# A change to a kernel

A Trainium2 kernel in Tile. Each change is traced through the code before it is run; then its result is given, and at the end why.

## The inputs

From the reference program:

~~~python
D_MODEL = 1024
BATCH = 1
SEQ = 1024
DEPTH = 1
DEC_BATCH = 8
DEC_SEQ = 4
PAST_LEN = 8192
PAGE_SIZE = 128
D_A = D_MODEL
HEAD_A = 64
N_HEADS_A = D_A // HEAD_A
DECAY_LORA = 64
ICLR_LORA = 64
GATE_LORA = 128
RWKV_COLS = 3 * D_A + DECAY_LORA + ICLR_LORA + GATE_LORA
GN_EPS = HEAD_A * 1e-5
D_LRU = D_MODEL
LRU_BLOCKS = 16
LRU_BS = D_LRU // LRU_BLOCKS
CONV_W = 4
LRU_C = 8.0
N_IN = RWKV_COLS + 2 * D_LRU + 2 * D_MODEL
D_FF = ((8 * D_MODEL // 3 + 255) // 256) * 256
ALPHA = (2.0 * DEPTH) ** 0.25
BETA = (8.0 * DEPTH) ** -0.25
LN_EPS = 1e-5
kernel_name = "rwkv7_rglru_gated_hybrid_step"
~~~

The reference program's inputs, by name, type and shape:

~~~text
x_prompt: float32 [1, 1024, 1024]
x_sample: float32 [8, 4, 1024]
state_shift: float32 [1, 8, 1024]
state_wkv: float32 [1, 8, 16, 64, 64]
state_conv: float32 [1, 8, 3, 1024]
state_lru: float32 [1, 8, 1024]
w_in: float32 [1, 1024, 7424]
tmix_mu: float32 [1, 3328]
w0: float32 [1, 1024]
w2_decay: float32 [1, 64, 1024]
a0: float32 [1, 1024]
a2_iclr: float32 [1, 64, 1024]
g2_gate: float32 [1, 128, 1024]
k_k: float32 [1, 1024]
k_a: float32 [1, 1024]
r_k: float32 [1, 16, 64]
lnx_g: float32 [1, 1024]
lnx_b: float32 [1, 1024]
conv_w: float32 [1, 4, 1024]
conv_b: float32 [1, 1024]
lru_wa: float32 [1, 16, 64, 64]
lru_ba: float32 [1, 16, 64]
lru_wi: float32 [1, 16, 64, 64]
lru_bi: float32 [1, 16, 64]
lru_lambda: float32 [1, 1024]
w_o: float32 [1, 1024, 1024]
ln1_g: float32 [1, 1024]
ln1_b: float32 [1, 1024]
w_ffn_gate: float32 [1, 1024, 2816]
w_ffn_up: float32 [1, 1024, 2816]
w_ffn_down: float32 [1, 2816, 1024]
ln2_g: float32 [1, 1024]
ln2_b: float32 [1, 1024]
~~~

## The kernel

This version passes the check below. Parts that the changes do not touch are left out, as marked.

~~~python
import math
from contextlib import ExitStack
import concourse.bass as bass
import concourse.tile as tile
from concourse import mybir
from concourse._compat import with_exitstack
F32 = mybir.dt.float32
F32R = mybir.dt.float32r
I32 = mybir.dt.int32
AF = mybir.ActivationFunctionType
OP = mybir.AluOpType
AX = mybir.AxisListType.X
PSUM = bass.MemoryType.PSUM
DRAM = bass.MemoryType.DRAM
ALPHA = 2.0 ** 0.25
GN_EPS = 64e-5
LN_EPS = 1e-5
DMA_OUT_IN = 7.0
DECAY_SCALE = -0.5 * math.exp(-0.5)
SH, SO, ZO, PO, W = 20, 28, 60, 64, 576
J_R, J_K, J_V, J_LW, J_LG, J_XB, J_GB, J_GA, J_GATEB = 0, 8, 16, 24, 25, 26, 34, 42, 50
(V_W0, V_A0, V_KK, V_KA, V_RK, V_LXG, V_LXB, V_CW0, V_CW1, V_CW2, V_CW3, V_CB, V_BA, V_BI,
 V_LAM, V_L1G, V_L1B) = range(17)
(D_W0H, D_A0H, D_KKH, D_NKK, D_KAH, D_KAQ, D_BAH, D_BIH, D_SP4, D_NSP4) = range(10)
C_ID, C_MP, C_SCAN, C_MS, C_MX, C_MB, C_SEL, C_BONES, C_N = 0, 128, 256, 768, 832, 1344, 1352, 1354, 1482
class Free:
    def __init__(self, tiles):
        self.free = list(tiles)
    def get(self):
        return self.free.pop(0)
    def put(self, *ts):
        self.free.extend(ts)
class Task:
    def __init__(self, gen, prio, ready):
        self.gen, self.prio, self.ready = gen, prio, ready
        self.base = ready
        self.pe = 0.0
class Ticker:
    BACKLOG = 1.0
    def __init__(self):
        self.tasks = []
        self.t = {"PE": 0.0, "ACT": 0.0, "DVE": 0.0}
        self.main = self.cur = Task(None, 0, 0.0)
        self.flags = set()
    def op(self, e, cost):
        c = self.cur
        at = max(self.t[e], c.base, 0.0 if e == "PE" else c.pe)
        if c is self.main and e != "PE":
            at = max(at, self.t["PE"])
        self.t[e] = at + cost
        if e == "PE":
            c.pe = self.t[e] + 0.1
        c.ready = max(c.ready, self.t[e] + 0.08)
    def add(self, gen, prio=1):
        self.tasks.append(Task(gen, prio, self.t["PE"]))
        self.tasks.sort(key=lambda x: x.prio)
    def tick(self):
        ran = False
        prev = self.cur
        for task in list(self.tasks):
            now = self.t["PE"]
            if task.ready > now + 0.1:
                continue
            if task.prio > 0 and max(self.t["ACT"], self.t["DVE"]) > now + self.BACKLOG:
                continue
            self.cur = task
# ... lines 67 to 76 left out
    def idle(self):
        if not self.tick() and self.tasks:
            self.t["PE"] = max(self.t["PE"] + 0.1, min(x.ready for x in self.tasks))
        else:
            self.t["PE"] += 0.05
    def wait(self, *names):
        n = 0
        while not all(x in self.flags for x in names):
            self.idle()
            n += 1
            assert n < 100000, names
    def drain(self):
        n = 0
        while self.tasks:
            self.idle()
            n += 1
            assert n < 100000
@with_exitstack
def tile_hybrid_step(ctx: ExitStack, tc: tile.TileContext, I, O):
    nc = tc.nc
    act, dve, pe, pool, sp = nc.scalar, nc.vector, nc.tensor, nc.gpsimd, nc.sync
    ctx.enter_context(tc.manual_schedule())
    keep = ctx.enter_context(tc.tile_pool(name="keep", bufs=1))
    dram = ctx.enter_context(tc.tile_pool(name="dram", bufs=1, space=DRAM))
    psp = ctx.enter_context(tc.tile_pool(name="psp", bufs=1, space=PSUM))
    banks = [psp.tile([128, 512], F32, name=f"bank{i}") for i in range(8)]
    mgd = dram.tile([8, 128, 1056], F32, name="mgd")
    def size(ap):
        n = 1
        for d in ap.shape[1:]:
            n *= d
        return n
    def A(out, in_, func=AF.Copy, scale=1.0, bias=0.0):
        aps = (not isinstance(scale, float)) + (not isinstance(bias, float))
        tk.op("ACT", 0.093 * (1 + aps) + size(out) / 1200.0)
        return act.activation(out, in_, func, bias=bias, scale=scale)
    def dcost(out, fast=False):
        tk.op("DVE", 0.07 + size(out) / (1920.0 if fast else 960.0))
    def TT(out, a, b, op):
        dcost(out)
        return dve.tensor_tensor(out, a, b, op=op)
    def STT(out, a, s, b, op0, op1):
        dcost(out)
        return dve.scalar_tensor_tensor(out, a, s, b, op0=op0, op1=op1)
    def TS(out, a, s0, s1=None, op0=OP.mult, op1=None):
        dcost(out, True)
        if op1 is None:
            return dve.tensor_scalar(out, a, s0, None, op0=op0)
        return dve.tensor_scalar(out, a, s0, s1, op0=op0, op1=op1)
    def TC(out, a):
        dcost(out)
        return dve.tensor_copy(out, a)
    def RED(out, a):
        dcost(a)
        return dve.tensor_reduce(out, a, op=OP.add, axis=AX)
    def SCAN(out, a, b, init):
        dcost(out)
        return dve.tensor_tensor_scan(out, a, b, init, op0=OP.mult, op1=OP.add)
    def MM(out, lhsT, rhs, start, stop, **kw):
        m, n = lhsT.shape[1], size(rhs)
        tk.op("PE", max(n, 0.8 * m) / 2400.0 if lhsT.dtype == F32R else 4 * max(m, n) / 2400.0)
        return pe.matmul(out, lhsT, rhs, start=start, stop=stop, **kw)
    def TR(out, in_, idn):
        tk.op("PE", 0.107)
        return pe.transpose(out, in_, idn)
    tk = Ticker()
    tick, F = tk.tick, tk.flags
    cst = keep.tile([128, C_N], F32, name="cst")
    sp.dma_start(cst, I["cst"])
    ident = cst[:, C_ID:C_ID + 128]
    class Weights:
        def __init__(self, p, srcs, nraw=2, nsplit=2):
            self.srcs = srcs
            self.raw = [p.tile([128, 8, 128], F32, name=f"wraw{i}") for i in range(nraw)]
            self.h = [p.tile([128, 8, 128], F32R, name=f"wh{i}") for i in range(nsplit)]
            self.l = [p.tile([128, 8, 128], F32R, name=f"wl{i}") for i in range(nsplit)]
            self.nl = 0
            self.parts = 0
            self.fill(0)
        def fill(self, upto):
            while self.nl < len(self.srcs) and self.nl < upto + len(self.raw):
                src, nk = self.srcs[self.nl]
                pool.dma_start(self.raw[self.nl % len(self.raw)][:, :nk], src)
                self.nl += 1
        PARTS = 2
        def split_part(self):
# ... lines 163 to 171 left out
            TT(l, raw, h.bitcast(F32), OP.subtract)
            self.ready = tk.t["DVE"]
            self.parts += 1
            if self.parts % self.PARTS == 0:
                self.fill(self.parts // self.PARTS)
        def get(self, j):
            while self.parts < self.PARTS * (j + 1):
                self.split_part()
            tk.t["PE"] = max(tk.t["PE"], self.ready)
            return self.h[j % len(self.h)], self.l[j % len(self.l)]
        def ahead(self, j, done):
            part = self.parts - self.PARTS * (j + 1)
            if part < self.PARTS and done >= (part + 0.5) / (self.PARTS + 1):
                self.split_part()
    with ExitStack() as zctx:
        zp = zctx.enter_context(tc.tile_pool(name="z", bufs=1))
        def T(name, shape, dt=F32):
            return zp.tile(shape, dt, name=name)
# ... lines 190 to 192 left out
            for pr in range(4):
                for j in (J_R, J_K, J_V, J_XB, J_GB, J_GA, J_GATEB):
                    order += [j + 2 * pr, j + 2 * pr + 1]
        wst = Weights(zp, [(I["win"][j], 8) for j in order])
        mu = T("mu", [128, 26])
        omu = T("omu", [128, 26])
        vec = T("vec", [128, 17, 8])
        dv = T("dv", [128, 10, 8])
        sp.dma_start(mu, I["mu"])
        sp.dma_start(vec, I["vecs"])
        xh = T("xh", [128, 8, 556], F32R)
        xl = T("xl", [128, 8, 556], F32R)
        temps = Free([T(f"t{i}", [128, W]) for i in range(8)])
        def load_x(p):
            src, c0 = (I["xA"], 0) if p == 0 else (I["xB"], 44)
            for k in range(8):
                t = temps.get()
                sp.dma_start(t[:, c0:556], src[:, k])
                A(xh[:, k, c0:556], t[:, c0:556])
                TT(xl[:, k, c0:556], t[:, c0:556], xh[:, k, c0:556].bitcast(F32), OP.subtract)
                temps.put(t)
        load_x(0)
        def derive():
            TS(omu, mu, -1.0, 1.0, op0=OP.mult, op1=OP.add)
            for d, v, s, b in ((D_W0H, V_W0, 0.5, 0.0), (D_A0H, V_A0, 0.5, 0.0), (D_KKH, V_KK, 0.5, 0.0),
# ... lines 218 to 220 left out
            lam = vec[:, V_LAM]
            s0, s1, s2, s3 = [T(f"sm{i}", [128, 8]) for i in range(4)]
            TS(s0, lam, -1.0, None, op0=OP.mult)
            TT(s0, s0, lam, OP.min)
            A(s1, s0, AF.Exp)
            TS(s0, s1, 2.0, None, op0=OP.add)
            dve.reciprocal(s2, s0)
            TT(s0, s1, s2, OP.mult)
            TT(s1, s0, s0, OP.mult)
            TS(s2, s1, 1.0 / 17, 1.0 / 15, op0=OP.mult, op1=OP.add)
            for n in (13, 11, 9, 7, 5, 3, 1):
                TT(s2, s2, s1, OP.mult)
                TS(s2, s2, 1.0 / n, None, op0=OP.add)
            TT(s2, s2, s0, OP.mult)
            TS(s3, lam, -1.0, 0.0, op0=OP.mult, op1=OP.max)
            TS(s2, s2, 2.0, None, op0=OP.mult)
            TT(s2, s2, s3, OP.add)
            TS(dv[:, D_SP4], s2, 4.0, None, op0=OP.mult)
            TS(dv[:, D_NSP4], s2, -4.0, None, op0=OP.mult)
        derive()
        def V(v, q):
            return vec[:, v, q:q + 1]
        def D(d, q):
            return dv[:, d, q:q + 1]
        zrs = Free([T(f"zr{i}", [128, W]) for i in range(2)])
        zlast = T("zlast", [128, 26])
        wa = T("wa", [128, W])
        sgs = [T(f"sg{i}", [128, W]) for i in range(2)]
        rz, kz = T("rz", [128, 2, W]), T("kz", [128, 2, W])
        vzs = [T(f"vz{i}", [128, 2, W]) for i in range(1)]
        rkk = T("rkk", [128, 2, W])
        ge, ta = T("ge", [128, 2, W]), T("ta", [128, 2, W])
        pp = T("pp", [128, 8 * 65 + 40])
        arm = T("arm", [128, 2, 8, 2, 2, 64])
        bk = T("bk", [128, 2, 8, 2, 64])
        rb = T("rb", [128, 2, 8, 64])
        nz = T("nz", [128, 2, 8, 64])
        tdv = T("tdv", [128, 2, 8, 32])
        pc = T("pc", [128, 2, 8])
        pcs = T("pcs", [128, 2, 8])
        bn, bt = T("bn", [128, 32, 32]), T("bt", [128, 32, 32])
        btmp = T("btmp", [128, 256])
        n2 = T("n2", [128, 32])
        sus = [T(f"su{i}", [128, 2, 2, 2, 64]) for i in range(3)]
        xss = [T(f"xs{i}", [128, 2, 64]) for i in range(1)]
        sps = [T(f"sp{i}", [128, 2, 64]) for i in range(1)]
        bkh = [T(f"bkh{i}", [128, 2, 2, 64]) for i in range(2)]
        bkt = [T(f"bkt{i}", [128, 2, 128]) for i in range(2)]
        ybs = Free([T(f"yb{i}", [128, 8, 64]) for i in range(2)])
        y1s = Free([T(f"y1_{i}", [128, 2, 256]) for i in range(2)])
        gss = Free([T(f"gs{i}", [128, 3, 8]) for i in range(4)])
        sst = T("sst", [128, 8, 64])
        xcar, hcar = T("xcar", [128, 8, 3]), T("hcar", [128, 8])
        las = [T(f"la{i}", [128, 2, 2, 128]) for i in range(2)]
        lws = [T(f"lw{i}", [128, 2, 2, 128]) for i in range(2)]
        ars, bks = T("ars", [128, 2, 2, 32]), T("bks", [128, 2, 2, 32])
        scs = T("scs", [128, 2, 64])
        zs = T("zs", [128, 2, 32])
        s0t = T("s0t", [128, 2, 8, 64])
        arx = T("arx", [128, 8, 64])
        v4 = T("v4", [128, 4, 32])
        bks2 = T("bks2", [128, 2, 64])
        bkts = T("bkts", [128, 64])
        uvs = T("uvs", [128, 64])
        xsm = T("xsm", [128, 64])
        ysm = T("ysm", [128, 2, 64])
        h0s = T("h0s", [128, 8, 8])
        scrN = dram.tile([68, 1024], F32, name="scrN")
        scrZ = dram.tile([68, 1024], F32, name="scrZ")
        scrT = dram.tile([64, 1024], F32, name="scrT")
        ssd = dram.tile([2, 2, 2, 8, 32], F32, name="ssd")
        sss = dram.tile([2, 2, 32], F32, name="sss")
        maskP = cst[:, C_MP:C_MP + 128]
        scanm = cst[:, C_SCAN:C_SCAN + 512]
        maskS = cst[:, C_MS:C_MS + 64]
        maskX = cst[:, C_MX:C_MX + 512].rearrange("p (b t) -> p b t", b=8)
        maskB = cst[:, C_MB:C_MB + 8]
        sel = cst[:, C_SEL:C_SEL + 2]
        bones = cst[:, C_BONES:C_BONES + 128]
        dve.memset(pp, 1.0)
        for v in vzs:
            dve.memset(v[:, :, 0:SO], 0.0)
        for s in range(2):
            pool.memset(rkk[:, s], 0.0)
        sp.dma_start(h0s, I["h0"])
        G = Free([banks[0], banks[1]])
        Bk = Free([banks[2], banks[3], banks[4]])
        bank_m, bank_c, bank_y = banks[5], banks[6], banks[7]
        units = [(p, pr) for p in range(2) for pr in range(4)]
        SLOT = 4
        def gemm_tile(idx, p, j, consume):
            wh, wl = wst.get(idx)
            rw = j < 26
            pieces = ((0 if rw else 8, 300), (300, 556)) if p == 0 else ((44, 556),)
            slot = SLOT if p == 0 else 3
            for pi, (c0, c1) in enumerate(pieces):
                ps = G.get()
                n = 0
                for k in range(8):
                    for a, b in ((wh, xh), (wh, xl), (wl, xh)):
                        MM(ps[:, :c1 - c0], a[:, k], b[:, k, c0:c1], start=n == 0, stop=n == 23)
                        n += 1
                        if n % slot == 0:
                            wst.ahead(idx, (24 * pi + n) / (24 * len(pieces)))
                            tick()
                consume(c0 + SH, c1 + SH, ps, pi == len(pieces) - 1)
                G.put(ps)
        def rwkv_consume(p, j, dst, done=None):
            state = {}
            def f(t0, t1, ps, last):
                if not state:
                    state["zr"] = zrs.get()
                zr = state["zr"]
                n = t1 - t0
                A(zr[:, t0:t1], ps[:, :n])
                d0 = max(t0, SO)
                A(dst[:, d0:t1], ps[:, d0 - t0:n], AF.Copy, scale=omu[:, j:j + 1])
                if last:
                    if p == 1:
                        A(zr[:, PO - 1:PO], zlast[:, j:j + 1])
                    STT(dst[:, PO:W], zr[:, PO - 1:W - 1], mu[:, j:j + 1], dst[:, PO:W], OP.mult, OP.add)
                    if p == 0:
                        STT(dst[:, SO:ZO], zr[:, SO - 8:ZO - 8], mu[:, j:j + 1], dst[:, SO:ZO], OP.mult, OP.add)
                        A(zlast[:, j:j + 1], zr[:, W - 1:W])
                    zrs.put(zr)
                    if done:
                        done()
            return f
        def evac(dst, func=AF.Copy, scale=1.0, done=None):
            def f(t0, t1, ps, last):
                A(dst[:, t0:t1], ps[:, :t1 - t0], func, scale=scale)
                if last and done:
                    done()
            return f
        def span(p):
            return slice(SO if p == 0 else PO, W)
        def pieces(p):
            return ((SO, 320), (320, W)) if p == 0 else ((PO, W),)
        def bg_mm(p, lhsT, rhs, use):
            for t0, t1 in pieces(p):
                while not Bk.free:
                    yield
                ps = Bk.get()
                MM(ps[:lhsT.shape[1], :t1 - t0], lhsT, rhs[:, t0:t1], start=True, stop=True)
                yield
                use(t0, t1, ps)
                Bk.put(ps)
            yield
        def get_temp():
            while not temps.free:
                yield
            return temps.get()
        def wkv(u):
            p, pr = units[u]
            sl = span(p)
            la, vz = las[u % 2], vzs[0]
            for i in range(2):
                while (u, "rk", i) not in F:
                    yield
                q = 2 * pr + i
                r, k = rz[:, i], kz[:, i]
                t1 = yield from get_temp()
                yield from bg_mm(p, la[0:64, i, 0], wa[0:64],
                                 lambda a, b, ps: A(t1[:, a:b], ps[:, :b - a], AF.Tanh, 0.5, D(D_W0H, q)))
                A(t1[:, sl], t1[:, sl], AF.Copy, DECAY_SCALE, DECAY_SCALE)
                SCAN(t1[:, PO:W], scanm, t1[:, PO:W], 0.0)
                if p == 0:
                    for t in range(1, 4):
                        c = SO + 8 * t
                        TT(t1[:, c:c + 8], t1[:, c:c + 8], t1[:, c - 8:c], OP.add)
                yield
                t4 = yield from get_temp()
                yield from bg_mm(p, la[64:128, i, 0], wa[64:128],
                                 lambda a, b, ps: A(t4[:, a:b], ps[:, :b - a], AF.Tanh, 0.5, D(D_A0H, q)))
                ppp = pp[:, 0:520].rearrange("p (c t) -> p c t", t=65)
# ... lines 396 to 400 left out
                yield
                t5 = yield from get_temp()
                A(t5[:, sl], t4[:, sl], AF.Identity, D(D_KAH, q), D(D_KAQ, q))
                t6 = yield from get_temp()
                A(t6[:, sl], k[:, sl], AF.Square, V(V_KK, q))
                TT(t5[:, sl], t5[:, sl], k[:, sl], OP.mult)
                yield
                if i == 0:
                    while u > 0 and not ((u - 1, "chain") in F and (u - 1, "samp") in F and (u - 1, "fin") in F):
                        yield
                A(pc[:, i], ppp[:, :, 64])
# ... lines 412 to 419 left out
                if p == 0:
                    TT(bks[:, i, 1], t5[:, SO:ZO], t1[:, SO:ZO], OP.mult)
                yield
                yield from bg_mm(p, sel, t6, lambda a, b, ps: A(t5[0:2, a:b], ps[0:2, :b - a]))
                for f in range(2):
                    sp.dma_start(ssd[:, f, i], t5[0:2, PO:W].rearrange("h (c f t) -> h f c t", f=2, t=32)[:, f])
# ... lines 426 to 490 left out
            def part(g):
                f = g % 2
                return nz[32 * g:32 * g + 32, :, :, 32 * f:32 * f + 32].rearrange("p i c t -> p (i c) t")
# ... lines 494 to 567 left out
            def ahead(c):
                if c >= 0:
                    for i in range(2):
                        TS(bkh[c % 2][:, i], bk[:, i, c], pc[:, i, c:c + 1], None, op0=OP.mult)
                m = 128 if c < 7 else 64
                for i in range(2):
                    TR(mv[0:m, i], vz[:, i, PO + 64 * c:PO + 64 * c + m], ident)
                if c >= 0:
                    for i in range(2):
                        TR(mv[:, 2 + i], bkh[c % 2][:, i].rearrange("p a t -> p (a t)"), ident)
            def ahead_evac(c):
                if c >= 0:
                    A(sus[c % 3][0:64, :, :, 1, :],
                      mv[0:64, 0:2, None, 64:128].to_broadcast([64, 2, 2, 64]))
                if c < 7:
                    A(sus[(c + 1) % 3][64:128, :, :, 0, :],
                      mv[64:128, 0:2, None, 0:64].to_broadcast([64, 2, 2, 64]))
                if c >= 0:
                    A(bkt[c % 2], mv[:, 2:4])
# ... lines 587 to 603 left out
            def rbu(c, h):
                hb = slice(64 * h, 64 * h + 64)
                par = slice(64 * (c % 2), 64 * (c % 2) + 64)
                for i in range(2):
                    MM(yv[par, (c // 2) % 2, i, h], rb[hb, i, c], sus[c % 3][hb, i, 1, h],
                              start=False, stop=True, skip_group_check=True)
            def y_done(c):
                rbu(c, 1)
                if c % 4 == 3:
                    while not ybs.free:
                        yield
                    yb = ybs.get()
                    A(yb, bank_y.rearrange("p (g v) -> p g v", v=64))
                    tk.add(finish(u, c // 4, yb), 2)
            for c in range(8):
# ... lines 619 to 626 left out
                if c:
                    yield from y_done(c - 1)
                for i in range(2):
                    for h in range(2):
                        MM(yv[par, slot, i, h], arm[:, i, c, h, 1], su[:, i, 0, h],
                                  start=c % 4 < 2 and i == 0 and h == 0, stop=False, skip_group_check=True)
                for h in range(2):
                    hb = slice(64 * h, 64 * h + 64)
                    TT(spt[hb], su[hb, :, 0, h], pc[hb, :, c:c + 1].to_broadcast([64, 2, 64]), OP.mult)
                yield
                for h in range(2):
# ... lines 638 to 640 left out
                A(su[0:64, :, 1, 0], cu[0:64])
                TC(su[64:128, :, 1, 1], cu[64:128])
                yield
                rbu(c, 0)
# ... lines 645 to 656 left out
                yield
            TR(bank_c[0:64, 0:128], sst[:, 2 * pr], ident)
            yield from y_done(7)
            if p == 1:
                for i in range(2):
                    pool.dma_start(O["wkv_p"][2 * pr + i], sst[:, 2 * pr + i])
            F.add((u, "chain"))
        def group_norm(y, ng):
            g3 = gss.get()
            s, v, t = [g3[:, x, 0:ng] for x in range(3)]
            bc = [128, ng, 64]
            RED(s, y)
            TS(s, s, 1.0 / 64, None, op0=OP.mult)
            TT(y, y, s.rearrange("p (g o) -> p g o", o=1).to_broadcast(bc), OP.subtract)
            sq = yield from get_temp()
            sqv = sq[:, 0:64 * ng].rearrange("p (g v) -> p g v", v=64)
            A(sqv, y, AF.Square)
            yield
            RED(v, sqv)
            temps.put(sq)
            TS(v, v, 1.0 / 64, GN_EPS, op0=OP.mult, op1=OP.add)
            TS(s.bitcast(I32), v.bitcast(I32), 1, None, op0=OP.logical_shift_right)
            TS(s.bitcast(I32), s.bitcast(I32), -1.0, float(0x5F3759DF), op0=OP.mult, op1=OP.add)
            for _ in range(3):
                TT(t, s, s, OP.mult)
                TT(t, t, v, OP.mult)
                TS(t, t, -0.5, 1.5, op0=OP.mult, op1=OP.add)
                TT(s, s, t, OP.mult)
            TT(y, y, s.rearrange("p (g o) -> p g o", o=1).to_broadcast(bc), OP.mult)
            gss.put(g3)
            yield
        def gate_out(u, y1, c0, n):
            p, pr = units[u]
            la, vz, sg = las[u % 2], vzs[0], sgs[p]
            cs = slice(c0, c0 + n)
            while not Bk.free:
                yield
            pbo = Bk.get()
            bo = pbo[:, 0:2 * n].rearrange("p (i t) -> p i t", i=2)
            for i in range(2):
                MM(bo[:, i], bones, rkk[:, i, cs], start=True, stop=True)
            yield
            tb = yield from get_temp()
            bv = tb[:, 0:2 * n].rearrange("p (i t) -> p i t", i=2)
            TT(bv, bo, vz[:, :, cs], OP.mult)
            TT(y1, y1, bv, OP.add)
            temps.put(tb)
            for i in range(2):
                MM(bo[:, i], la[:, i, 1], sg[:, cs], start=True, stop=True)
            yield
            TT(y1, y1, bo, OP.mult)
            Bk.put(pbo)
            while (u, "p2") not in F:
                yield
            STT(y1, ta[:, :, cs], 1.0, y1, OP.add, OP.mult)
            TT(y1, y1, ge[:, :, cs], OP.add)
            o = 1024 if c0 == SO else 512 * p + c0 - PO
            for i in range(2):
                pool.dma_start(mgd[2 * pr + i, :, o:o + n], y1[:, i])
            yield
        def finish(u, cg, yb):
            p, pr = units[u]
            yield from group_norm(yb, 8)
            while not (Bk.free and y1s.free):
                yield
            ps, y1 = Bk.get(), y1s.get()
            yv = yb.rearrange("p (s i h) v -> p s i (h v)", s=2, i=2)
            pv = ps.rearrange("p (i s t) -> p i s t", i=2, s=2)
            for i in range(2):
                for s in range(2):
                    TR(pv[:, i, s], yv[:, s, i], ident)
            yield
            for i in range(2):
                q = 2 * pr + i
                A(y1[:, i], ps[:, 256 * i:256 * i + 256], AF.Identity, V(V_LXG, q), V(V_LXB, q))
            Bk.put(ps)
            ybs.put(yb)
            yield from gate_out(u, y1, PO + 256 * cg, 256)
            y1s.put(y1)
            if cg == 1:
                while p == 0 and (u, "samp") not in F:
                    yield
                F.add((u, "fin"))
        def sample(u):
            p, pr = units[u]
            vz = vzs[0]
            while (u, "v") not in F:
                yield
            while not Bk.free:
                yield
            ps = Bk.get()
            ps2 = None
            for i in range(2):
                TC(v4, vz[:, i, None, SO:ZO].to_broadcast([128, 4, 32]))
                TC(bks2, bks[:, i].rearrange("p a t -> p (a t)")[:, None, :].to_broadcast([128, 2, 64]))
                TT(arx, ars[:, i].rearrange("p a t -> p (a t)")[:, None, :].to_broadcast([128, 8, 64]), maskX, OP.mult)
                TR(ps[:, 0:128], v4.rearrange("p a t -> p (a t)"), ident)
                TR(ps[:, 128:256], bks2.rearrange("p a t -> p (a t)"), ident)
                yield
                for h in range(2):
                    b = slice(64 * h + 32, 64 * h + 64)
                    A(uvs[b], ps[b, 64 * h:64 * h + 64])
                    hb = slice(64 * h, 64 * h + 64)
                    A(bkts[hb], ps[hb, 128 + 64 * h:192 + 64 * h])
                yield
                xy = ps[:, 256:320]
                for h in range(2):
                    hb = slice(64 * h, 64 * h + 64)
                    kb = slice(64 * h + 32, 64 * h + 64)
                    for b in range(8):
                        MM(xy[hb], arx[hb, b], s0t[hb, i, b], start=b == 0, stop=False,
                                  skip_group_check=True)
                    MM(xy[hb], scs[kb, i], uvs[kb], start=False, stop=False, skip_group_check=True)
# ... lines 770 to 780 left out
                for h in range(2):
                    a, b = slice(64 * h, 64 * h + 32), slice(64 * h + 32, 64 * h + 64)
                    MM(xy[b], scs[a, i, 32:64], uvs[a], start=False, stop=True, skip_group_check=True)
                TT(arx, uvs[:, None, :].to_broadcast([128, 8, 64]),
                   maskB.rearrange("p (b o) -> p b o", o=1).to_broadcast([128, 8, 64]), OP.mult)
                A(ysm[:, i], xy)
                yield
                while not Bk.free:
                    yield
                ps2 = Bk.get()
                for h in range(2):
                    hb = slice(64 * h, 64 * h + 64)
                    MM(ps2[hb], bkts[hb], arx[hb].rearrange("p b v -> p (b v)"), start=True, stop=True)
                yield
                TT(s0t[:, i], s0t[:, i], ps2.rearrange("p (b v) -> p b v", b=8), OP.add)
                TT(s0t[:, i], s0t[:, i], pcs[:, i].rearrange("p (b o) -> p b o", o=1).to_broadcast([128, 8, 64]), OP.mult)
                Bk.put(ps2)
                pool.dma_start(O["wkv_s"][2 * pr + i], s0t[:, i].rearrange("p b v -> p (b v)"))
                yield
            yield from group_norm(ysm, 2)
            while not y1s.free:
                yield
            y1 = y1s.get()
            for i in range(2):
                for h in range(2):
                    b = slice(64 * h + 32, 64 * h + 64)
                    MM(ps[64 * h:64 * h + 64, 32 * i:32 * i + 32], ysm[b, i], ident[b, b],
                              start=True, stop=True)
            yield
            yt = y1[:, :, 0:32]
            for i in range(2):
                q = 2 * pr + i
                A(yt[:, i], ps[:, 32 * i:32 * i + 32], AF.Identity, V(V_LXG, q), V(V_LXB, q))
            Bk.put(ps)
            yield from gate_out(u, yt, SO, 32)
            y1s.put(y1)
            F.add((u, "samp"))
        def lru(u, xps):
            p, pr = units[u]
            sl = span(p)
            lw = lws[u % 2]
            av, mv, iv = [], [], []
            for i in range(2):
                q = 2 * pr + i
                xp = xps[i]
                ut = yield from get_temp()
                A(ut[:, sl], xp[:, sl], AF.Identity, V(V_CW3, q), V(V_CB, q))
                for j in range(3):
                    STT(ut[:, PO:W], xp[:, PO - 3 + j:W - 3 + j], V(V_CW0 + j, q), ut[:, PO:W], OP.mult, OP.add)
                    if p == 0:
                        o = SO - 24 + 8 * j
                        STT(ut[:, SO:ZO], xp[:, o:o + 32], V(V_CW0 + j, q), ut[:, SO:ZO], OP.mult, OP.add)
                if p == 0:
                    A(xcar[:, q], xp[:, W - 3:W])
                    pool.dma_start(O["conv_s"][:, q], xp[:, SO + 8:ZO])
                else:
                    pool.dma_start(O["conv_p"][:, q], xp[:, W - 3:W])
                temps.put(xp)
                yield
                t1 = yield from get_temp()
                yield from bg_mm(p, lw[:, i, 0], ut,
                                 lambda a, b, ps: A(t1[:, a:b], ps[:, :b - a], AF.Tanh, 0.5, D(D_BAH, q)))
                t5 = yield from get_temp()
                yield from bg_mm(p, lw[:, i, 1], ut,
                                 lambda a, b, ps: A(t5[:, a:b], ps[:, :b - a], AF.Tanh, 0.5, D(D_BIH, q)))
                t2 = yield from get_temp()
                A(t2[:, sl], t1[:, sl], AF.Exp, D(D_NSP4, q), D(D_NSP4, q))
                STT(t5[:, sl], t5[:, sl], 1.0, ut[:, sl], OP.add, OP.mult)
# ... lines 849 to 851 left out
                STT(t1[:, sl], ut[:, sl], 1.0, t1[:, sl], OP.add, OP.mult)
                temps.put(ut)
                av.append(t2), mv.append(t1), iv.append(t5)
                yield
            while (u, "gb") not in F:
                yield
            for i in range(2):
# ... lines 859 to 861 left out
            for i in range(2):
# ... lines 863 to 878 left out
                TT(ge[:, i, sl], ge[:, i, sl], m[:, sl], OP.mult)
                temps.put(a, m, b)
                yield
            F.add((u, "lru"))
        def gate_b(u, i, tb):
            p, pr = units[u]
            sl = span(p)
            while (u, "lru") not in F:
                yield
            STT(ge[:, i, sl], tb[:, sl], 1.0, ge[:, i, sl], OP.add, OP.mult)
            temps.put(tb)
            if i == 1:
                F.add((u, "p2"))
        def temp_wait():
            while not temps.free:
                tick()
            return temps.get()
        idx = 0
        for u, (p, pr) in enumerate(units):
            la, lw = las[u % 2], lws[u % 2]
            sp.dma_start(la, I["lora"][pr])
            sp.dma_start(lw, I["lruw"][pr])
            if pr == 0:
                sg = sgs[p]
                if p == 1:
                    tk.wait((u - 1, "ew"))
                    load_x(1)
                def lw_done():
                    A(wa[0:64, span(p)], wa[0:64, span(p)], AF.Tanh)
                def lg_done():
                    A(sg[:, span(p)], sg[:, span(p)], AF.Tanh, 0.5)
                    TS(sg[:, span(p)], sg[:, span(p)], 0.5, 0.5, op0=OP.mult, op1=OP.add)
                gemm_tile(idx, p, J_LW, rwkv_consume(p, J_LW, wa, lw_done))
                gemm_tile(idx + 1, p, J_LG, rwkv_consume(p, J_LG, sg, lg_done))
                idx += 2
            if u:
                tk.wait((u - 1, "ew"))
            for j, dst in ((J_R, rz), (J_K, kz)):
                for i in range(2):
                    f = (lambda i=i: F.add((u, "rk", i))) if j == J_K else None
                    gemm_tile(idx, p, j + 2 * pr + i, rwkv_consume(p, j + 2 * pr + i, dst[:, i], f))
                    idx += 1
                    if j == J_K and i == 0:
                        tk.add(wkv(u), 0)
            if u:
                tk.wait((u - 1, "fin"))
            if p == 0:
                sp.dma_start(s0t, I["s0"][pr])
            vz = vzs[0]
            for i in range(2):
                f = (lambda: F.add((u, "v"))) if i == 1 else None
                gemm_tile(idx, p, J_V + 2 * pr + i, rwkv_consume(p, J_V + 2 * pr + i, vz[:, i], f))
                idx += 1
            xps = []
            for i in range(2):
                q = 2 * pr + i
                xp = temp_wait()
                if p == 0:
                    sp.dma_start(xp[:, SO - 24:SO], I["convb"][:, q])
                else:
                    A(xp[:, PO - 3:PO], xcar[:, q])
                gemm_tile(idx, p, J_XB + q, evac(xp))
                idx += 1
                xps.append(xp)
            tk.add(lru(u, xps), 3)
            for i in range(2):
                f = (lambda: F.add((u, "gb"))) if i == 1 else None
                gemm_tile(idx, p, J_GB + 2 * pr + i, evac(ge[:, i], done=f))
                idx += 1
            for i in range(2):
                gemm_tile(idx, p, J_GA + 2 * pr + i, evac(ta[:, i], AF.Tanh, 0.5))
                idx += 1
            for i in range(2):
                tb = temp_wait()
                gemm_tile(idx, p, J_GATEB + 2 * pr + i, evac(tb, AF.Tanh, 0.5,
                                                            lambda i=i, tb=tb: tk.add(gate_b(u, i, tb), 2)))
                idx += 1
        tk.drain()
        sp.dma_start(O["lru_p"], hcar)
    G = Free([banks[0], banks[1], banks[2]])
    TP = [banks[3], banks[4], banks[5], banks[6]]
    PIECES = ((0, 384), (384, 768), (768, 1056))
    with ExitStack() as fctx:
        fp = fctx.enter_context(tc.tile_pool(name="f", bufs=1))
        hh = fp.tile([128, 8, 1056], F32R, name="hh")
        hl = fp.tile([128, 8, 1056], F32R, name="hl")
        acc = fp.tile([128, 8, 1056], F32, name="acc")
        l1 = fp.tile([128, 2, 8], F32, name="l1")
        lng = fp.tile([128, 2, 1024], F32, name="lng")
        st = [fp.tile([128, 2, 6], F32, name=f"st{i}") for i in range(2)]
        ag = [fp.tile([128, 4], F32, name=f"ag{i}") for i in range(2)]
# ... lines 970 to 973 left out
        def gemm_pieces(wh, wl, mh, ml, nk, pieces, consume, ahead=None):
            for x, pi in enumerate(pieces):
# ... lines 976 to 986 left out
                consume(pi, c0, c1, ps)
                G.put(ps)
        def blocks(pi):
            c0, c1 = PIECES[pi]
            return [(b, min(b + 128, c1)) for b in range(c0, c1, 128)]
        nstat = [0]
        def stats(pa, pb, m):
            n = nstat[0] % 2
            nstat[0] += 1
            for x, ps in enumerate((pa, pb)):
                dve.bn_stats(st[n][0:m, x], ps[0:m])
            a = ag[n]
            dve.bn_aggr(a[0:m, 0:2], st[n][0:m])
            TS(a[0:m, 2:3], a[0:m, 1:2], LN_EPS, None, op0=OP.add)
            A(a[0:m, 2:3], a[0:m, 2:3], AF.Sqrt)
            dve.reciprocal(a[0:m, 3:4], a[0:m, 2:3])
            return a
        with ExitStack() as octx:
            op_ = octx.enter_context(tc.tile_pool(name="o", bufs=1))
            woh = op_.tile([128, 8, 8, 128], F32R, name="woh")
            wol = op_.tile([128, 8, 8, 128], F32R, name="wol")
            wraw = [op_.tile([128, 8, 128], F32, name=f"woraw{i}") for i in range(2)]
# ... lines 1009 to 1013 left out
            xts = [op_.tile([128, 384], F32, name=f"xt{i}") for i in range(2)]
            yns = [op_.tile([128, 1024], F32, name=f"yn{i}") for i in range(2)]
# ... lines 1016 to 1054 left out
                    def cons(pi, c0, c1, ps, j=j):
                        xt = xts[j % 2]
                        sp.dma_start(xt[:, 0:c1 - c0], I["xT"][j, :, c0:c1])
                        STT(acc[:, j, c0:c1], xt[:, 0:c1 - c0], ALPHA, ps[:, :c1 - c0], OP.mult, OP.add)
# ... lines 1059 to 1061 left out
        with ExitStack() as hctx:
            hp = hctx.enter_context(tc.tile_pool(name="hid", bufs=1))
            SPL = (6, 6, 5, 5)
# ... lines 1065 to 1075 left out
            uh = hp.tile([128, 6, 1056], F32R, name="uh")
            ul = hp.tile([128, 6, 1056], F32R, name="ul")
            sg2 = hp.tile([128, 1056], F32, name="sg2")
            hts = [hp.tile([128, 384], F32, name=f"ht{i}") for i in range(2)]
            outs = [hp.tile([128, 1024], F32, name=f"out{i}") for i in range(2)]
            idx = 0
            def ln2(pi):
                for n, (b0, b1) in enumerate(blocks(pi)):
                    m = b1 - b0
                    pa, pb = TP[2 * (n % 2)], TP[2 * (n % 2) + 1]
                    for k in range(8):
                        TR((pa, pb)[k // 4][0:m, 128 * (k % 4):128 * (k % 4) + 128],
                                     acc[:, k, b0:b1], ident)
                    yield
                    a = stats(pa, pb, m)
# ... lines 1091 to 1098 left out
            for s, n in enumerate(SPL):
                for t in range(n):
                    def c_gate(pi, c0, c1, ps):
                        A(sg2[:, c0:c1], ps[:, :c1 - c0], AF.Silu)
                    def c_up(pi, c0, c1, ps, t=t):
                        ht = hts[pi % 2][:, 0:c1 - c0]
                        TT(ht, sg2[:, c0:c1], ps[:, :c1 - c0], OP.mult)
                        A(uh[:, t, c0:c1], ht)
                        TT(ul[:, t, c0:c1], ht, uh[:, t, c0:c1].bitcast(F32), OP.subtract)
# ... lines 1108 to 1112 left out
                for pis in (((0,), (1,), (2,)) if last else ((0, 1, 2),)):
                    for j in range(8):
                        def c_down(pi, c0, c1, ps, j=j):
                            TT(acc[:, j, c0:c1], acc[:, j, c0:c1], ps[:, :c1 - c0], OP.add)
# ... lines 1117 to 1119 left out
                    if last:
                        tk.add(ln2(pis[0]))
            tk.drain()
    sp.dma_start(O["shift"][0:1], I["xtok"][1023:1024])
    sp.dma_start(O["shift"][1:9], I["xtok"][1048:1056])
def _consts():
    import numpy as np
    c = np.zeros((128, C_N), np.float32)
    p = np.arange(128)
    c[:, C_ID:C_ID + 128] = np.eye(128)
    t = np.arange(64)
    s = (p % 64)[:, None]
    c[:, C_MP:C_MP + 64] = s < t
    c[:, C_MP + 64:C_MP + 128] = s <= t
    c[:, C_SCAN:C_SCAN + 512] = (np.arange(512) % 64) != 0
    t = np.arange(32)
    s = (p % 32)[:, None]
    same = (s % 8) == (t % 8)
    c[:, C_MS:C_MS + 32] = same & (s < t)
    c[:, C_MS + 32:C_MS + 64] = same & (s <= t)
    c[:, C_MX:C_MX + 512] = (np.arange(8)[:, None] == (np.arange(64) % 8)).reshape(1, 512)
    c[:, C_MB:C_MB + 8] = (p % 8)[:, None] == np.arange(8)
    c[:, C_SEL:C_SEL + 2] = (p // 64)[:, None] == np.arange(2)
    c[:, C_BONES:C_BONES + 128] = (p // 64)[:, None] == (p // 64)
    return c
def _layout(inputs):
    import numpy as np
    x = {k: np.asarray(v) for k, v in inputs.items()}
    f = np.ascontiguousarray
    g = lambda n: x[n][0]
    d = {}
    xp = x["x_prompt"][0]
    xs = x["x_sample"].transpose(1, 0, 2).reshape(32, 1024)
    z4 = np.zeros((4, 1024), np.float32)
    ch = lambda a: f(a.T.reshape(8, 128, -1).transpose(1, 0, 2))
    d["xA"] = ch(np.concatenate([g("state_shift"), xs, z4, xp[:512]]))
    d["xB"] = ch(xp[512:])
    d["xtok"] = f(np.concatenate([xp, xs]))
    d["xT"] = f(d["xtok"].T.reshape(8, 128, 1056))
    cols = lambda w: f(w.reshape(-1, 128, w.shape[1] // 128, 128).transpose(2, 1, 0, 3))
    d["win"] = cols(g("w_in"))
    d["wo"] = cols(g("w_o"))
    d["wgu"] = f(np.stack([cols(g("w_ffn_gate")), cols(g("w_ffn_up"))], 1))
    d["wdn"] = cols(g("w_ffn_down"))
    d["mu"] = f(g("tmix_mu").reshape(26, 128).T)
    v = [g("w0"), g("a0"), g("k_k"), g("k_a"), g("r_k").reshape(-1), g("lnx_g"), g("lnx_b"),
         *g("conv_w"), g("conv_b"), g("lru_ba").reshape(-1), g("lru_bi").reshape(-1), g("lru_lambda"),
         g("ln1_g"), g("ln1_b")]
    d["vecs"] = f(np.stack(v).reshape(17, 8, 128).transpose(2, 0, 1))
    la = np.stack([np.concatenate([g("w2_decay"), g("a2_iclr")]), g("g2_gate")])
    d["lora"] = f(la.reshape(2, 128, 4, 2, 128).transpose(2, 1, 3, 0, 4))
    lw = np.zeros((4, 128, 2, 2, 128), np.float32)
    for n, nm in enumerate(("lru_wa", "lru_wi")):
        w = g(nm).reshape(4, 2, 2, 64, 64)
        for h in range(2):
            s = slice(64 * h, 64 * h + 64)
            lw[:, s, :, n, s] = w[:, :, h].transpose(0, 2, 1, 3)
    d["lruw"] = lw
    s0 = g("state_wkv").reshape(8, 4, 2, 2, 64, 64)
    d["s0"] = f(s0.transpose(1, 3, 5, 2, 0, 4).reshape(4, 128, 2, 8, 64))
    d["convb"] = f(g("state_conv").transpose(2, 1, 0).reshape(8, 128, 24).transpose(1, 0, 2))
    d["h0"] = f(g("state_lru").T.reshape(8, 128, 8).transpose(1, 0, 2))
    d["ln2_g"], d["ln2_b"] = f(g("ln2_g")), f(g("ln2_b"))
    d["cst"] = _consts()
    return d
_OUTS = {"y": (1056, 1024), "shift": (9, 1024), "wkv_p": (8, 128, 64), "conv_p": (128, 8, 3), "lru_p": (128, 8),
         "wkv_s": (8, 128, 512), "conv_s": (128, 8, 24), "lru_s": (128, 8, 8)}
def _results(r):
    import numpy as np
    y = r["y"]
    yp = y[:1024].reshape(1, 1024, 1024)
    ys = y[1024:].reshape(4, 8, 1024).transpose(1, 0, 2)
    wp = r["wkv_p"].reshape(16, 64, 64).transpose(0, 2, 1)[None, None]
    ws = r["wkv_s"].reshape(16, 64, 8, 64).transpose(2, 0, 3, 1)[None]
    cp = r["conv_p"].transpose(2, 1, 0).reshape(1, 1, 3, 1024)
    cs = r["conv_s"].reshape(128, 8, 3, 8).transpose(3, 2, 1, 0).reshape(1, 8, 3, 1024)
    lp = r["lru_p"].T.reshape(1, 1, 1024)
    ls = r["lru_s"].transpose(2, 1, 0).reshape(1, 8, 1024)
    out = (yp, ys, r["shift"][0:1][None], wp, cp, lp, r["shift"][1:9][None], ws, cs, ls)
    return tuple(np.ascontiguousarray(o) for o in out)
def kernel(**inputs):
    import concourse.bacc as bacc
    from concourse.bass_utils import run_bass_kernel_spmd
    nc = bacc.Bacc("TRN2", target_bir_lowering=False, num_devices=1)
    arrays, I, O = {}, {}, {}
    for name, a in _layout(inputs).items():
        arrays[f"in_{name}"] = a
        I[name] = nc.dram_tensor(f"in_{name}", a.shape, mybir.dt.from_np(a.dtype), kind="ExternalInput").ap()
    for name, shape in _OUTS.items():
        O[name] = nc.dram_tensor(f"out_{name}", shape, F32, kind="ExternalOutput").ap()
# ... lines 1210 to 1214 left out
~~~

## The check

Each version is built for the chip and then run in the instruction-level simulator with its race detector on. The run must end, and the outputs must be finite and agree with the reference within bounds. A version can fail by a data race, a semaphore race, a deadlock, NaN or inf, wrong values, a read of memory that it has not written, or a refusal by the build. The simulator fills memory that was never written with NaN and refuses most reads of bytes that still belong to an earlier tile. Tile gives a tile its slot at its first write; tiles of one tag take their slots in the order in which the code first writes them, while other ready work may be reordered; a deadlock over slots is found when the kernel is built.

## Change 1, to the kernel above

~~~diff
--- before.py
+++ after.py
@@ -22,7 +22,7 @@
 (V_W0, V_A0, V_KK, V_KA, V_RK, V_LXG, V_LXB, V_CW0, V_CW1, V_CW2, V_CW3, V_CB, V_BA, V_BI,
  V_LAM, V_L1G, V_L1B) = range(17)
 (D_W0H, D_A0H, D_KKH, D_NKK, D_KAH, D_KAQ, D_BAH, D_BIH, D_SP4, D_NSP4) = range(10)
-C_ID, C_MP, C_SCAN, C_MS, C_MX, C_MB, C_SEL, C_BONES, C_N = 0, 128, 256, 768, 832, 1344, 1352, 1354, 1482
+C_ID, C_MP, C_SCAN, C_MS, C_MX, C_MB, C_SEL, C_BONES, C_N = 0, 128, 256, 768, 832, 896, 904, 906, 1034
 class Free:
     def __init__(self, tiles):
         self.free = list(tiles)
@@ -202,7 +202,7 @@
         sp.dma_start(vec, I["vecs"])
         xh = T("xh", [128, 8, 556], F32R)
         xl = T("xl", [128, 8, 556], F32R)
-        temps = Free([T(f"t{i}", [128, W]) for i in range(8)])
+        temps = Free([T(f"t{i}", [128, W]) for i in range(9)])
         def load_x(p):
             src, c0 = (I["xA"], 0) if p == 0 else (I["xB"], 44)
             for k in range(8):
@@ -247,7 +247,7 @@
         wa = T("wa", [128, W])
         sgs = [T(f"sg{i}", [128, W]) for i in range(2)]
         rz, kz = T("rz", [128, 2, W]), T("kz", [128, 2, W])
-        vzs = [T(f"vz{i}", [128, 2, W]) for i in range(1)]
+        vzs = [T(f"vz{i}", [128, 2, W]) for i in range(2)]
         rkk = T("rkk", [128, 2, W])
         ge, ta = T("ge", [128, 2, W]), T("ta", [128, 2, W])
         pp = T("pp", [128, 8 * 65 + 40])
@@ -272,12 +272,11 @@
         sst = T("sst", [128, 8, 64])
         xcar, hcar = T("xcar", [128, 8, 3]), T("hcar", [128, 8])
         las = [T(f"la{i}", [128, 2, 2, 128]) for i in range(2)]
-        lws = [T(f"lw{i}", [128, 2, 2, 128]) for i in range(2)]
+        lw = T("lw", [128, 2, 2, 128])
         ars, bks = T("ars", [128, 2, 2, 32]), T("bks", [128, 2, 2, 32])
         scs = T("scs", [128, 2, 64])
         zs = T("zs", [128, 2, 32])
         s0t = T("s0t", [128, 2, 8, 64])
-        arx = T("arx", [128, 8, 64])
         v4 = T("v4", [128, 4, 32])
         bks2 = T("bks2", [128, 2, 64])
         bkts = T("bkts", [128, 64])
@@ -293,7 +292,7 @@
         maskP = cst[:, C_MP:C_MP + 128]
         scanm = cst[:, C_SCAN:C_SCAN + 512]
         maskS = cst[:, C_MS:C_MS + 64]
-        maskX = cst[:, C_MX:C_MX + 512].rearrange("p (b t) -> p b t", b=8)
+        maskX = cst[:, C_MX:C_MX + 64].rearrange("p (b o t) -> p b o t", b=8, o=1)
         maskB = cst[:, C_MB:C_MB + 8]
         sel = cst[:, C_SEL:C_SEL + 2]
         bones = cst[:, C_BONES:C_BONES + 128]
@@ -373,7 +372,9 @@
         def wkv(u):
             p, pr = units[u]
             sl = span(p)
-            la, vz = las[u % 2], vzs[0]
+            la, vz = las[u % 2], vzs[u % 2]
+            while u > 0 and (u - 1, "p2") not in F:
+                yield
             for i in range(2):
                 while (u, "rk", i) not in F:
                     yield
@@ -687,7 +688,7 @@
             yield
         def gate_out(u, y1, c0, n):
             p, pr = units[u]
-            la, vz, sg = las[u % 2], vzs[0], sgs[p]
+            la, vz, sg = las[u % 2], vzs[u % 2], sgs[p]
             cs = slice(c0, c0 + n)
             while not Bk.free:
                 yield
@@ -739,17 +740,20 @@
                 F.add((u, "fin"))
         def sample(u):
             p, pr = units[u]
-            vz = vzs[0]
+            vz = vzs[u % 2]
             while (u, "v") not in F:
                 yield
             while not Bk.free:
                 yield
             ps = Bk.get()
-            ps2 = None
+            ax = yield from get_temp()
+            arx = ax[:, 0:512].rearrange("p (b t) -> p b t", b=8)
             for i in range(2):
                 TC(v4, vz[:, i, None, SO:ZO].to_broadcast([128, 4, 32]))
                 TC(bks2, bks[:, i].rearrange("p a t -> p (a t)")[:, None, :].to_broadcast([128, 2, 64]))
-                TT(arx, ars[:, i].rearrange("p a t -> p (a t)")[:, None, :].to_broadcast([128, 8, 64]), maskX, OP.mult)
+                TT(arx.rearrange("p b (s t) -> p b s t", t=8),
+                   ars[:, i].rearrange("p a (s t) -> p (a s) t", t=8)[:, None].to_broadcast([128, 8, 8, 8]),
+                   maskX.to_broadcast([128, 8, 8, 8]), OP.mult)
                 TR(ps[:, 0:128], v4.rearrange("p a t -> p (a t)"), ident)
                 TR(ps[:, 128:256], bks2.rearrange("p a t -> p (a t)"), ident)
                 yield
@@ -797,6 +801,7 @@
                 Bk.put(ps2)
                 pool.dma_start(O["wkv_s"][2 * pr + i], s0t[:, i].rearrange("p b v -> p (b v)"))
                 yield
+            temps.put(ax)
             yield from group_norm(ysm, 2)
             while not y1s.free:
                 yield
@@ -818,7 +823,8 @@
         def lru(u, xps):
             p, pr = units[u]
             sl = span(p)
-            lw = lws[u % 2]
+            while (u, "ew") not in F:
+                yield
             av, mv, iv = [], [], []
             for i in range(2):
                 q = 2 * pr + i
@@ -895,9 +901,7 @@
             return temps.get()
         idx = 0
         for u, (p, pr) in enumerate(units):
-            la, lw = las[u % 2], lws[u % 2]
-            sp.dma_start(la, I["lora"][pr])
-            sp.dma_start(lw, I["lruw"][pr])
+            sp.dma_start(las[u % 2], I["lora"][pr])
             if pr == 0:
                 sg = sgs[p]
                 if p == 1:
@@ -920,15 +924,14 @@
                     idx += 1
                     if j == J_K and i == 0:
                         tk.add(wkv(u), 0)
-            if u:
-                tk.wait((u - 1, "fin"))
-            if p == 0:
-                sp.dma_start(s0t, I["s0"][pr])
-            vz = vzs[0]
+            vz = vzs[u % 2]
             for i in range(2):
                 f = (lambda: F.add((u, "v"))) if i == 1 else None
                 gemm_tile(idx, p, J_V + 2 * pr + i, rwkv_consume(p, J_V + 2 * pr + i, vz[:, i], f))
                 idx += 1
+            if u:
+                tk.wait((u - 1, "p2"))
+            sp.dma_start(lw, I["lruw"][pr])
             xps = []
             for i in range(2):
                 q = 2 * pr + i
@@ -941,6 +944,10 @@
                 idx += 1
                 xps.append(xp)
             tk.add(lru(u, xps), 3)
+            if u:
+                tk.wait((u - 1, "fin"))
+            if p == 0:
+                sp.dma_start(s0t, I["s0"][pr])
             for i in range(2):
                 f = (lambda: F.add((u, "gb"))) if i == 1 else None
                 gemm_tile(idx, p, J_GB + 2 * pr + i, evac(ge[:, i], done=f))
@@ -1137,7 +1144,7 @@
     same = (s % 8) == (t % 8)
     c[:, C_MS:C_MS + 32] = same & (s < t)
     c[:, C_MS + 32:C_MS + 64] = same & (s <= t)
-    c[:, C_MX:C_MX + 512] = (np.arange(8)[:, None] == (np.arange(64) % 8)).reshape(1, 512)
+    c[:, C_MX:C_MX + 64] = np.eye(8).reshape(1, 64)
     c[:, C_MB:C_MB + 8] = (p % 8)[:, None] == np.arange(8)
     c[:, C_SEL:C_SEL + 2] = (p // 64)[:, None] == np.arange(2)
     c[:, C_BONES:C_BONES + 128] = (p // 64)[:, None] == (p // 64)
~~~

### Trace

**Step 1. The diff, hunk by hunk.**
- Constants: the maskX part of `cst` goes from 512 to 64 columns, and `C_N` from 1482 to 1034.
- `temps`: 8 to 9 tiles of [128, 576] F32.
- `vzs`: 1 to 2 tiles of [128, 2, 576], used as `vzs[u % 2]` in wkv, gate_out, sample and the main loop.
- `lws` (two tiles) becomes one `lw`. The tile `arx` goes; sample takes a temp `ax` and views 512 columns of it.
- `maskX` becomes [128, 8, 1, 8], and its multiply has three free dims.
- wkv first waits for `(u-1,"p2")`; lru first waits for `(u,"ew")`.
- Main: the wait for `fin` and the s0t load move behind the XB tiles; a wait for `p2` and the lw load come before them.
- `_consts` writes `np.eye(8)`.

**Step 2. Constant offsets.** 832 + 64 = 896, + 8 = 904, + 2 = 906, + 128 = 1034. `_consts` and the views use the same names, so the layout agrees.

**Step 3. Does the new mask mean the same?** Old: entry (b, t) is b == t % 8 over 64 columns. New: eye(8) at (b, t), repeated over s = 0..7 by broadcast; column 8s+t gets b == t. For b = 3, columns 3, 11, ..., 59 are set in both forms. `ars[:, i]` is [128, 2, 32]; "a (s t) -> (a s) t" gives [128, 8, 8] in the same order as the old (a t). Values agree.

**Step 4. Is that operand legal?** The mask has steps 8, 0, 1 in three free dims and partition in dim 0. The ISA layout has three dims in the s3s3d3 form. Three free dims are also used by the kept activation into `sus[...][:, :, 1, :]`, which only suggests and does not prove it for VectorE. No refusal can be shown here.

**Step 5. Space.** The net change is +2304 (temp) + 4608 (vz) − 2048 (lw) − 2048 (arx) − 1792 (cst) = +1024 bytes. The z pool is large, so the total is added up in bytes per partition for the new version.
- Tiles of 2304: temps 9, zr 2, wa 1, sg 2, rz and kz 4, vz 4, rkk 2, ge and ta 4: 28 × 2304 = 64512.
- Tiles of 4096: Weights 6 (raw 2, h 2, l 2), arm 4, bk 2, rb 1, nz 1, bn and bt 2, s0t 1: 17 × 4096 = 69632. Running 134144.
- Tiles of 2048: tdv 1, su 3, bkh and bkt 2 together, yb 2, y1 2, sst 1, la 2, lw 1: 14 × 2048 = 28672. Running 162816.
- xh and xl: 2 × 8 × 556 × 4 = 35584. Running 198400.
- btmp 1024; xs and sp 1024; ars and bks 1024; scs and v4 1024; bks2 and ysm 1024; zs, bkts, uvs, xsm 1024: 6144. Running 204544.
- h0s 256: 204800. pp 560 × 4 = 2240: 207040. cst 1034 × 4 = 4136: 211176.
- vec 544 and dv 320: 212040. mu, omu, zlast 312: 212352. sm 128: 212480. pc and pcs 128, n2 128: 212736. gss 384: 213120. xcar and hcar 128: 213248.

The Trainium skill, on the SBUF page, gives 224 KiB active less 16 KiB of DMA-descriptor scratch, about 208 KiB usable: 229376 − 16384 = 212992 bytes. The new total exceeds that by 256 bytes. The old total was 213248 − 1024 = 212224, which fits with 768 to spare. Rounding of the 104-byte tiles and of cst would only add.

**Step 6. Can any of these share bytes?** Every tile in `zp` comes through `T(name, ...)` with its own name, in a pool with `bufs=1`, so each has its own slot; `cst` in `keep` stays live throughout. The later `f`, `o` and `hid` pools open after `zctx` closes and do not lower the peak. The left-out lines 190 to 192 build `order`; the unseen part of derive could only add. Finding: the z pool asks for more than the usable SBUF, if the 16 KiB carveout is exact.

**Step 7. The one lw.** The load `sp.dma_start(lw, I["lruw"][pr])` now follows `tk.wait((u - 1, "p2"))`. gate_b sets p2 only after `(u,"lru")`, which lru adds at its end, so lru(u−1) has issued all reads of lw before the new load is issued. Tile adds the semaphores. At u = 0 the load precedes `tk.add(lru(...))`. Ordered.

**Step 8. vz alternation.** gate_out and sample of u read `vzs[u % 2]`; V tiles of u = 2 write vzs[0], last read by u = 0. Main waited for `(0,"fin")` during u = 1, and for p = 0 fin waits for samp. Both tiles get the memset of columns 0:SO, so V transposes read no unwritten bytes there. The names match throughout.

**Step 9. The moved fin wait.** ge and ta of u−1 are read in gate_out up to fin. The GB and GA tiles write ge and ta after the moved wait, and lru writes ge only after "gb". s0t is loaded after fin(u−1), and sample's reads of it come from a task whose start lies in left-out lines; whether sample(u) can be issued before the s0t load is not printed. wkv itself waits for chain, samp and fin at i == 0, which delays its later part but not provably past main's load.

**Step 10. Can the tickers lock?** wkv(u) needs p2(u−1), which needs lru(u−1), which needs ew(u−1), set by wkv(u−1): no cycle in the flags. For temps, lru holds 3 from i = 0 and up to 4 at i = 1, main holds 2 `tb`, sample holds 1 `ax`: 10 against 9. sample frees `ax` without another temp, but needs a second bank `ps2`, and gate_out holds a bank while it waits for a temp. With two finish tasks and sample holding the three banks, a lock is conceivable; whether the tick order reaches it depends on left-out lines. It stays open.

**Step 11. arx in a temp.** `ax` is taken before the loop, and put back after the last matmul that reads arx (ps2, i = 1) has been issued. Reads of 0:512 follow the full write by TT. Closed.

**Step 12. Weighing.** The space excess of 256 bytes is independent of the schedule and is met when the pool is laid out, before any instruction runs. The open points are the mask operand of step 4, the tick lock of step 10 and the s0t order of step 9, all only possible. What could rescue the version is a usable limit slightly above 208 KiB, since the stated figure is approximate. The forecast is a refusal by the build for lack of SBUF space.

Verdict before the run: the build refuses it (chance of passing: 42 in 100).

### Result

The version was refused by the build.

~~~text
ValueError: Not enough space for pool "z" with 204.28125 kb per partition, max_allocated=0 in MemoryType.SB. There was 203.78125 kb per partition left
  Pool allocated at kernel.py:187
  line 1218, in kernel: tile_hybrid_step(tc, I, O)
~~~

## Trying a fix

Step 5 found this space fault. Pool "z" asks for 204.28125 kb against 203.78125 left: 512 bytes over, where step 5 counted 256. Letting `v4` view `bks2` frees exactly 512, and the 64 spare columns of `ax` hold `bkts`, for 256 bytes of margin.

~~~diff
--- before.py
+++ after.py
@@ -278,7 +278,6 @@
         zs = T("zs", [128, 2, 32])
         s0t = T("s0t", [128, 2, 8, 64])
-        v4 = T("v4", [128, 4, 32])
         bks2 = T("bks2", [128, 2, 64])
-        bkts = T("bkts", [128, 64])
+        v4 = bks2.rearrange("p a (b t) -> p (a b) t", t=32)
         uvs = T("uvs", [128, 64])
         xsm = T("xsm", [128, 64])
@@ -749,11 +748,12 @@
             ax = yield from get_temp()
             arx = ax[:, 0:512].rearrange("p (b t) -> p b t", b=8)
+            bkts = ax[:, 512:576]
             for i in range(2):
                 TC(v4, vz[:, i, None, SO:ZO].to_broadcast([128, 4, 32]))
+                TR(ps[:, 0:128], v4.rearrange("p a t -> p (a t)"), ident)
                 TC(bks2, bks[:, i].rearrange("p a t -> p (a t)")[:, None, :].to_broadcast([128, 2, 64]))
                 TT(arx.rearrange("p b (s t) -> p b s t", t=8),
                    ars[:, i].rearrange("p a (s t) -> p (a s) t", t=8)[:, None].to_broadcast([128, 8, 8, 8]),
                    maskX.to_broadcast([128, 8, 8, 8]), OP.mult)
-                TR(ps[:, 0:128], v4.rearrange("p a t -> p (a t)"), ident)
                 TR(ps[:, 128:256], bks2.rearrange("p a t -> p (a t)"), ident)
                 yield
~~~

The pool shrinks by 768 bytes to 203.53125 kb. The transpose of `v4` is now issued before `bks2` overwrites it, and `bkts` is last read before `temps.put(ax)`. A left-out use of `bkts` outside `sample` would fail. The larger risk is a hidden second fault: the lock of step 10, or `sample` issued before the moved `s0t` load, as step 9 left open. Chance of passing: 66 in 100.

The patched version passed the check.

The run confirms that pool "z" now fits and that the version passes; nothing was run on a chip. The patch cures the fault for the check. It frees 768 bytes and keeps every saving of the change. What it gives up is overlap: the copy into `bks2` must wait until the transpose has read `v4`. The need of the move of `bkts` into `ax` is not proven.

## Why change 1 failed

The rule is the message's: a pool must fit, padding included, in what the pools already open leave. The Trainium skill's SBUF page gives only about 208 KiB usable.

Pool "z" grows by 2816 bytes: 2304 for a ninth temp and 4608 for a second `vz`, less 2048 for the one `lw` and 2048 for `arx`. The cut of `C_N` takes 1792 bytes from `cst`, in the pool `keep`, so the net growth is 1024.

By the message's figures the kernel before the change needed 206368 of 206880 bytes and fitted with 512 to spare. That margin protected it.

On a chip. The build refuses this version, so no program exists and nothing reaches a chip.

The trace in hindsight. Step 5 decided it. Its raw sum of 213248 recounts, and 256 over and 768 under are right against 212992 without padding. As statements of the fit they are false: the excess, which step 12 repeats as 256, is 512, and the old version had 512 to spare, not 768. Padding accounts for 96 of the 256 missing bytes: 72 in z, where `mu`, `omu` and `zlast` go from 104 to 128 each, and 24 in `cst`. The other 160 are a limit lower than 212992, which no printed line explains.

Step 10 takes `ew` to be set by wkv, in left-out lines, so that is a guess. Step 6 says that every tile in `zp` comes through `T(name, ...)`, which is false: the six tiles of `Weights` are made by `p.tile` directly. Each has its own name, so the finding of step 6 holds.

The refusal tests neither of the doubts in steps 4 and 9. The patched version keeps the mask operand, the moved waits and loads, and the count of temps, so there they did not fail the check.

To carry over. When a change adds whole tiles to a pool that nearly fills SBUF and pays for them by removing others, add up the pool in bytes with padding and count what is left after the pools already open, `keep` here.
